# A change to a kernel

A Trainium2 kernel in raw Bass. Each change is traced through the code before it is run; then its result is given, and at the end why.

## The inputs

From the reference program:

~~~python
D_MODEL = 1024
BATCH = 1
SEQ = 128
DEPTH = 2
DEC_BATCH = 1
DEC_SEQ = 512
PAST_LEN = 128
GRID_W = 64
HEAD_DIM = 64
A_HEADS = 8
A_KV_HEADS = 2
WINDOW = 128
ATTN_BLOCK = 128
B_HEADS = 4
CONV_W = 5
GDN_CHUNK = 64
C_HEADS = 4
HGRN_CHUNK = 64
D_A = A_HEADS * HEAD_DIM
D_KV = A_KV_HEADS * HEAD_DIM
D_B = B_HEADS * HEAD_DIM
D_C = C_HEADS * HEAD_DIM
D_MIX = D_A + D_B + D_C
D_IN = (D_A + 2 * D_KV) + (4 * D_B + 4 * B_HEADS) + 5 * D_C
D_FF = 2816
N_EXPERTS = 8
TOP_K = 2
EXPERT_FF = 1024
ROPE_THETA = 10000.0
NORM_EPS = 1e-5
MASK_VALUE = -1e30
TINY = 1e-30
F32 = jnp.float32
kernel_name = 'hybrid_flow_backbone_step'
~~~

The reference program's inputs, by name, type and shape:

~~~text
x_prompt: float32 [1, 128, 1024]
x_sample: float32 [1, 512, 1024]
cache_k: float32 [1, 2, 128, 2, 64]
cache_v: float32 [1, 2, 128, 2, 64]
state_gdn: float32 [1, 2, 2, 4, 64, 64]
state_hgrn: float32 [1, 2, 2, 4, 64, 64]
c: float32 [1, 1024]
c_ctx: float32 [1024]
w_mod: float32 [2, 1024, 6144]
b_mod: float32 [2, 6144]
w_in: float32 [2, 1024, 3088]
conv_w: float32 [2, 5, 768]
attn_sink: float32 [2, 8]
gdn_a_log: float32 [2, 2, 4]
gdn_dt_bias: float32 [2, 2, 4]
gdn_norm_w: float32 [2, 64]
hgrn_lb: float32 [2, 2, 256]
hgrn_norm_w: float32 [2, 64]
w_out: float32 [2, 1024, 1024]
ln_g: float32 [2, 2, 1024]
ln_b: float32 [2, 2, 1024]
ffn_w1: float32 [1, 1024, 2816]
ffn_w3: float32 [1, 1024, 2816]
ffn_w2: float32 [1, 2816, 1024]
moe_router: float32 [1, 1024, 8]
moe_router_b: float32 [1, 8]
moe_w1: float32 [1, 8, 1024, 1024]
moe_w3: float32 [1, 8, 1024, 1024]
moe_w2: float32 [1, 8, 1024, 1024]
~~~

## The kernel

This version passes the check below. Parts that the changes do not touch are left out, as marked.

~~~python
from contextlib import ExitStack
import numpy as np
import concourse.bass as bass
from concourse import mybir
ALU = mybir.AluOpType
ACT = mybir.ActivationFunctionType
F32 = mybir.dt.float32
F16 = mybir.dt.float16
AX_X = mybir.AxisListType.X
P = 128
D = 1024
KT = D // P
LAT = 512
CTX = 128
NT = LAT + CTX
TT = NT // P
DEPTH = 2
HD = 64
# ... lines 19 to 22 left out
CONV = 5
PADW = NT + 6
CVW = NT + 2
SLAB = 256
LEV = 7
NEAR = [0, 1, 2, 3, 4, 7]
UNITS = 20
SLOTS = 4
# ... lines 31 to 39 left out
          ("mk", 2 * 8 * P), ("rev", 2 * P), ("am", 5 * P), ("tie", 64), ("mean", 1), ("tile", 17), ("cos", LAT), ("sin", LAT),
          ("zero", D), ("near", 2 * 6 * 32)]
CONST_AT = {}
_at = 0
for _n, _w in _WIDTH:
    CONST_AT[_n] = (_at, _w)
    _at += _w
NCONST = _at
# ... lines 48 to 72 left out
    mk = np.zeros((P, 8, P))
# ... lines 74 to 83 left out
    mk = np.stack([mk, mk[::-1, :, ::-1]], 1)[:, :, NEAR].reshape(4, 32, 2, 6, 4, 32)
# ... lines 85 to 87 left out
    before = np.where(b >= a, 0.0, -1e30)
    after = np.where(b <= a, 0.0, -1e30)
# ... lines 90 to 94 left out
def chunk(d, n):
    return 4 if n == 4 else (n if d == 0 else 3 - n)
def cv_col(c):
    return c * P + (2 if c == 4 else 0)
# ... lines 99 to 108 left out
def psum_plan():
# ... lines 110 to 113 left out
    for l in range(DEPTH):
# ... lines 115 to 119 left out
        for x in range(len(units)):
# ... lines 121 to 125 left out
            if x:
                j.append("O" + units[x - 1])
            if l == 0 and x % 2:
# ... lines 129 to 139 stand in the diff
            j += [f"0:E{u + 1}"] if u + 1 < UNITS else []
            j += [f"1:hk{n + 1}"] if x == 1 and n < 4 else []
            j += [f"2:A{u}", f"3:B{u}"]
# ... lines 143 to 155 left out
    plan, turns, base, turn = {}, [0] * SLOTS, {}, 0
    for n, name in enumerate(names):
        for l, at in loops.items():
            if n == at:
                base[l] = list(turns)
        slot = turn % SLOTS
# ... lines 162 to 189 left out
        for l, at in loops.items():
# ... lines 191 to 207 left out
def backbone_kernel(nc, x_prompt, x_sample, cache_k, cache_v, state_gdn, state_hgrn, c, c_ctx, w_mod, b_mod, w_in,
# ... lines 209 to 211 left out
    PS, PS_BASE = psum_plan()
    WP, WP_BASE, WNAMES, SPLIT, SPLIT_BASE = weight_plan()
# ... lines 214 to 220 left out
    with ctx:
# ... lines 222 to 227 left out
        def over(name, shape, at, dt=F32):
            return nc.alloc_sbuf_tensor_at(name, shape, dt, offset=at)
        ADDR = {}
# ... lines 231 to 235 left out
        arena = sb("arena", [P, KT * NT + 5 * NT])
        extra = sb("extra", [P, 2560])
        PADN, CVN = 6 * PADW, 6 * CVW
        mix = sb("mix", [P, PADN + CVN + 6 * NT + TT * 768])
        wbuf = sb("wbuf", [P, 3, 2048])
        va = sb("va", [P, TT, P])
        cachek = sb("cachek", [P, P])
# ... lines 243 to 247 left out
        SG = sb("SG", [P, 4, P])
# ... lines 249 to 278 left out
        yb = [over("yb0", [P, D], ADDR["modrow"]), over("yb1", [P, D], SPARE)]
        sgate = over("sgate", [P, 2, 256], SPARE + 4096)
        aT = over("aT", [P, 3, 512], ADDR["va"], F16)
# ... lines 282 to 287 stand in the diff
        yg = over("yg", [P, 2, TT, D], ADDR["arena"] + 49152)
        slot_i = over("slot_i", [P, 2, 8], ADDR["gates"] + 512, mybir.dt.int32)
# ... lines 290 to 292 left out
        def mem(t, at, *shape):
            v = t[:, at:at + int(np.prod(shape))]
            if len(shape) == 2:
                return v.rearrange("p (a b) -> p a b", a=shape[0])
            if len(shape) == 3:
                return v.rearrange("p (a b c) -> p a b c", a=shape[0], b=shape[1])
            return v
# ... lines 300 to 306 left out
        ident, blk, rot, am, tie = (cst(n) for n in ("ident", "blk", "rot", "am", "tie"))
# ... lines 308 to 312 left out
        hg, mk, rev = cst("hg", 2, 8), cst("mk", 2, 8), cst("rev", 2)
        inc = hg[:, :, 7]
# ... lines 315 to 325 stand in the diff
        lfd = mem(mix, PADN + CVN + 6 * NT, TT * 512)
        iv = mem(mix, PADN + CVN + 6 * NT + TT * 512, TT, 256)
# ... lines 328 to 333 left out
        counts, tiles, firsts, ends, slotf, tilef = (mem(rts, 936 + 12 * i, n) for i, n in
# ... lines 335 to 348 left out
        lf2 = mem(arena, 0, TT * 512)
        sqb = mem(arena, 0, 4, CVW)
# ... lines 351 to 361 stand in the diff
        AH = [mem(arena, 6656, 8, P), mem(mix, 0, 8, P)]
        QB = [mem(arena, 7680, 4, P), mem(mix, 1024, 4, P)]
        KK = [mem(extra, 0, 2, 256), mem(mix, 1536, 2, 256)]
        KTt = [mem(extra, 512, 4, P), mem(mix, 2048, 4, P)]
        KD = [mem(extra, 1024, 2, 256), mem(mix, 2560, 2, 256)]
# ... lines 367 to 373 stand in the diff
        lbrow = mem(extra, 0, 2, 512)
        rows = mem(extra, 1024, 3, P)
        LA, BETA, ZA, SP, BG, EGL, GC, EGC = (gates[:, i] for i in range(8))
        w_full = [sem(f"w_full{i}") for i in range(3)]
        ps_full = [sem(f"ps_full{i}") for i in range(SLOTS)]
        ps_free = [sem(f"ps_free{i}") for i in range(SLOTS)]
        sg = {n: sem(n) for n in (
            "act_chain dve_chain pool_chain "
            "tab_in x_in rope_in cache_in state_in out_done yt_out rows_clear s_clear w_hi w_lo wr_hi wr_ready "
            "w_scaled mod_ready x_ready hi_ready oa_hi oa_lo om_hi om_lo a_hi a_lo "
            "siluc_ready lb_in lb_exp h_ready pad_zero conv_done conv_silu rope_ready sm_in sm_exp prob_ready "
# ... lines 385 to 391 stand in the diff
        st_full = [sem(f"st_full{i}") for i in range(3 * MQ)]
        xg_in = [sem(f"xg_in{i}") for i in range(2)]
# ... lines 394 to 407 left out
        class Lane:
            def __init__(self, eng, chain):
                self.eng, self.chain, self.made, self.took = eng, chain, {}, {}
            def do(self, ins, to=None):
                s = to or self.chain
                self.made[s] = self.made.get(s, 0) + 1
                ins.then_inc(sg[s], 1)
                self.eng.wait_ge(sg[s], self.made[s])
            def need(self, s, n=1):
                self.took[s] = self.took.get(s, 0) + n
                self.eng.wait_ge(sg[s], self.took[s])
            def full(self, job):
                slot, turn = PS[job]
                self.eng.wait_ge(ps_full[slot], turn + 1)
                return ps[:, slot]
            def free(self, ins, job):
                slot, turn = PS[job]
                ins.then_inc(ps_free[slot], 1)
                self.eng.wait_ge(ps_free[slot], turn + 1)
            def done(self, job):
                slot, turn = PS[job]
                self.eng.wait_ge(ps_free[slot], turn + 1)
        def wpiece(slot, n=256):
# ... lines 431 to 439 left out
        def split_parts(what):
            region, n, _ = split_of(what)
            return parts(region[:, 0:KT * n], KT, n)
        def heads_of(state, f):
# ... lines 444 to 453 stand in the diff
            return P - 1 if d == 0 else 0
        xo = [(x_sample, t * P) for t in range(4)] + [(x_prompt, 0)]
# ... lines 456 to 465 left out
        def _(sp):
            sp.dma_start(const[:, :], table[:, 0:NRES]).then_inc(sg["tab_in"], 16)
            for t in range(TT):
                src, r = xo[t]
                sp.dma_start(xin[:, t, :], src[0, r:r + P, :]).then_inc(sg["x_in"], 16)
            last = [None] * 3
            def freed(slot):
# ... lines 473 to 475 left out
                if what == "ffn":
                    sp.wait_ge(sg["w_lo"], SPLIT_BASE[l] + 3 * (SLABS[l] - 1) + slot + 1)
                elif what.startswith("mod"):
                    bank, turn = PS[f"{l}.mp{what[3:]}"]
                    sp.wait_ge(ps_full[bank], turn + 1)
                else:
                    sp.wait_ge(sg["w_lo"], SPLIT[f"{l}.{what}"] + 1)
            def fetch(name):
                slot, turn = WP[name]
# ... lines 485 to 487 left out
                dst = wpiece(slot)
# ... lines 489 to 496 left out
                elif what.startswith("wo"):
                    src = w_out[l][:, int(what[2]) * 256:int(what[2]) * 256 + 256]
# ... lines 499 to 508 left out
                for o, i in parts:
                    sp.dma_start(o, i).then_inc(w_full[slot], 64 // len(parts))
            def slab(l, w1, w3, w2, i):
                for slot, src, dst in ((0, w1, wpiece(0)), (1, w3, wpiece(1)),
                                       (2, w2, wbuf[:, 2, :].rearrange("p (t n) -> p t n", t=2))):
                    sp.wait_ge(sg["w_lo"], i * 3 + (SPLIT_BASE[l] + slot - 2))
                    sp.dma_start(dst, src).then_inc(w_full[slot], 64)
            for l in range(DEPTH):
                lo = 0 if l == 0 else WNAMES.index("1.qa0")
                for name in WNAMES[lo:WNAMES.index(f"{l}.wo3") + 1]:
                    if name == "0.wo0":
# ... lines 520 to 525 stand in the diff
                            sp.wait_ge(sg["out_done"], OUTS * l)
                        else:
                            sp.wait_ge(sg["s_clear"], 1)
                        for S, st in ((SG, state_gdn), (SH, state_hgrn)):
                            for f in range(2):
                                sp.dma_start(diag(S, f), heads_of(st[0, l], f)).then_inc(sg["state_in"], 16)
# ... lines 532 to 545 left out
            def stage(e, s, p, fresh=None):
                sp.dma_start(staged(s, p), expert(e, s, p), cond=fresh).then_inc(st_full[3 * (s % MQ) + p], 16)
            slot, turn = PS["1.wo7"]
            sp.wait_ge(ps_full[slot], turn + 1)
# ... lines 550 to 552 left out
            sp.wait_ge(sg["tiles_ready"], 1)
            owner, fresh = {}, {}
            for s in range(MS):
                if s + 4 < MS:
# ... lines 557 to 560 left out
                    for p in range(2):
                        sp.wait_ge(sg["m_lo13"], 2 * s + p + 1)
                        stage(bass.ds(owner[j], 1), s + 4, p, fresh[j])
                if 4 <= s + 1 < MS:
                    sp.wait_ge(sg["m_lo2"], s - 2)
# ... lines 566 to 571 left out
            for t in range(TT):
                sp.dma_start(xr[:, t, :], x1_rows[t * P:(t + 1) * P, :]).then_inc(sg["xr_in"], 16)
            for t in range(TT):
                sp.wait_ge(sg["lnb_ready"], t + 1)
                dst, r = yo[t]
                sp.dma_start(dst[0, r:r + P, :], yg[:, 0, t, :]).then_inc(sg["yt_out"], 16)
            sp.wait_ge(sg["yt_out"], 16 * TT)
            sp.wait_ge(sg["out_done"], OUTS * DEPTH)
        @block.gpsimd
        def _(pool):
# ... lines 582 to 588 left out
            def lower(l, what):
                L.need("w_hi")
                _, n, _ = split_of(what)
                L.do(g.tensor_tensor(split_parts(what)[1], wpiece(WP[f"{l}.{what}"][0], n), split_parts(what)[0],
                                     ALU.subtract), "w_lo")
            for l in range(DEPTH):
# ... lines 595 to 599 left out
                pool.dma_start(mem(arena, 4096, 2 * LAT), table[:, NRES:NRES + 2 * LAT]).then_inc(sg["rope_in"], 16)
                pool.dma_start(cachek[:, :], cache_k[0, l].rearrange("t g d -> t (g d)")).then_inc(sg["cache_in"], 16)
# ... lines 602 to 610 left out
                L.need("conv_silu")
                L.need("lf_ready")
# ... lines 613 to 644 stand in the diff
                    for d in range(2):
                        L.do(g.tensor_tensor(lp[n % 2][1][:, d], lf[:, chunk(d, n), d * 256:(d + 1) * 256],
# ... lines 647 to 674 left out
                for S, dst in ((SG, new_sg), (SH, new_sh)):
                    for f in range(2):
                        pool.dma_start(heads_of(dst[0, l], f), diag(S, f)).then_inc(sg["out_done"], 16)
# ... lines 678 to 709 left out
            def rows_of(j):
                pool.dma_start(xg[:, j % 2, :], xs_rows[j * P:(j + 1) * P, :]).then_inc(xg_in[j % 2], 16)
# ... lines 712 to 738 left out
        def _(act):
            L = Lane(act, "act_chain")
            a = nc.scalar
            def copy(dst, src, job=None, scale=1.0):
                ins = a.activation(dst, src, ACT.Copy, scale=scale)
                L.free(ins, job) if job else L.do(ins)
# ... lines 745 to 793 left out
            for l in range(DEPTH):
# ... lines 795 to 881 left out
                for t in range(TT):
                    s = L.full(J(f"kv{t}"))
                    copy(ktok[:, t, :], s[:, 0:256])
                    copy(vtok[:, t, :], s[:, 256:512], J(f"kv{t}"))
# ... lines 886 to 907 stand in the diff
                    for d in range(2):
                        L.do(a.activation(lp[n % 2][0][:, d], lf[:, chunk(d, n), d * 256:(d + 1) * 256], ACT.Copy),
# ... lines 910 to 1108 left out
        def _(dve):
            L = Lane(dve, "dve_chain")
            v_ = nc.vector
            def tt(o, x, y, op, to=None, job=None):
                ins = v_.tensor_tensor(o, x, y, op)
                L.free(ins, job) if job else L.do(ins, to)
            def ts(o, x, s1, op0, s2=None, op1=ALU.bypass, to=None, job=None):
                ins = v_.tensor_scalar(o, x, s1, s2, op0, op1)
                L.free(ins, job) if job else L.do(ins, to)
            def stt(o, x, s, y, op0, op1, to=None, job=None):
                ins = v_.scalar_tensor_tensor(out=o, in0=x, scalar=s, in1=y, op0=op0, op1=op1)
                L.free(ins, job) if job else L.do(ins, to)
# ... lines 1121 to 1165 left out
            for l in range(DEPTH):
# ... lines 1167 to 1258 left out
                def update(S, slot, weight, job, n, tile):
                    for d in range(2):
                        cc = chunk(d, n) * P
                        tt(hT[:, tile:tile + 2, cc:cc + P], hT[:, tile:tile + 2, cc:cc + P],
                           slot[:, d * 256:d * 256 + 256].rearrange("p (r i) -> p r i", r=2), ALU.add)
                    if n == 3:
                        L.free(v_.memset(S[:, :, :], 0.0), job)
                        return
                    for f in range(2):
                        r0, r1 = f * HD, (f + 1) * HD
                        for x in range(4):
                            stt(S[r0:r1, x, r0:r1], S[r0:r1, x, r0:r1], weight(f, x)[r0:r1],
# ... lines 1271 to 1302 stand in the diff
                def weigh_q(u):
                    n, x = divmod(u, 4)
                    d, r = divmod(x, 2)
                    cc = chunk(d, n) * P
# ... lines 1307 to 1315 left out
                def collect(n):
# ... lines 1317 to 1323 left out
                    tt(A[:, 0:3], A[:, 0:3], A[:, 3:6], ALU.add)
                    tt(A[:, 0], A[:, 0], A[:, 1], ALU.add)
# ... lines 1326 to 1332 stand in the diff
                for u in range(UNITS):
                    n, x = divmod(u, 4)
# ... lines 1335 to 1358 left out
                for t in range(4):
                    L.need("r_ready")
                    at = 2 * P + (t // 2) * 2 + l
# ... lines 1362 to 1472 left out
        def _(pe):
            L = Lane(pe, None)
            mm_, tr_ = nc.tensor.matmul, nc.tensor.transpose
            def open_(job):
                slot, turn = PS[job]
                if turn:
                    pe.wait_ge(ps_free[slot], turn)
                return ps[:, slot]
            def close(ins, job):
                ins.then_inc(ps_full[PS[job][0]], 1)
# ... lines 1483 to 1486 left out
            def mm(o, w, x, first=True, last=True):
                return mm_(o, w, x, start=first, stop=last, skip_group_check=True)
            def wide(s, w, x, first, last):
                mm(s[:, 0:LAT], w, x[:, 0:LAT], first, last)
                return mm(s[:, LAT:NT], w, x[:, LAT:NT], first, last)
# ... lines 1492 to 1535 left out
            for l in range(DEPTH):
# ... lines 1537 to 1629 left out
                for t in range(TT):
                    s = open_(J(f"kv{t}"))
                    cc = cv_col(t)
# ... lines 1633 to 1640 left out
                close(ins, J("gate"))
                if l == 0:
# ... lines 1643 to 1725 stand in the diff
                    if (l, n) == (0, 0):
                        L.need("hg_ready")
# ... lines 1728 to 1960 left out
    for i, shape in enumerate(_OUTS):
# ... lines 1962 to 1965 left out
~~~

## The check

Each version is built for the chip and then run in the instruction-level simulator with its race detector on. The run must end, and the outputs must be finite and agree with the reference within bounds. A version can fail by a data race, a semaphore race, a deadlock, NaN or inf, wrong values, a read of memory that it has not written, or a refusal by the build. The simulator fills memory that was never written with NaN and refuses most reads of bytes that still belong to an earlier tile. The race detector takes semaphore waits and drains, with what follows from them, as order. Queue order serves between TensorE's matmuls and transposes, except in the row-tile case below; on another engine it does not order a compute instruction's write after an earlier compute instruction's read, whatever the distance. It also counts as data races, when nothing orders them, two engines on one PSUM bank and 32-partition quadrant, reads included; two matmuls from different row tiles of one tiling mode into one bank and quadrant; and two Pool instructions in which different Q7 cores both read or both write the same 16 partitions, the cores being counted from each operand's start partition. A wait on an engine's compute instruction covers its earlier compute instructions. Most reads of SBUF or PSUM bytes last written under another tensor's name are refused, padding included.

## Change 1, to the kernel above

~~~diff
--- before.py
+++ after.py
@@ -129,11 +129,13 @@
                 j.append("*mt" + str(x // 2))
         j.append("O" + units[-1])
         j += [f"l2{t}" for t in range(4)] + [f"kv{t}" for t in range(TT)] + ["gate"]
-        for n in range(5):
-            j += [f"grow{n}", f"brow{n}", f"G{n}", f"KQ{n}"]
-            for v in range(LEV):
-                j += [f"W{n}_{v}"] + ([f"T{n}__{v}"] if 0 < v < LEV - 1 else []) + ([f"TT{n}_{v}"] if v else [])
-            j += [f"uw{n}", f"vn{n}", f"gs{n}"]
+        j += ["1:grow0", "1:rf0", "2:G0", "2:KQ0"]
+        for n in range(6):
+            a, c, s = n + 1 < 5, n < 5, n > 0
+            j += [f"0:c{n}"] * c + [f"1:grow{n + 1}"] * a + [f"0:w{n}_1"] * c + [f"3:vn{n - 1}"] * s
+            j += [f"0:t{n}_1"] * c + [f"1:rf{n + 1}"] * a + [f"0:w{n}_2"] * c + [f"3:gs{n - 1}"] * s
+            j += [f"0:t{n}_2"] * c + [f"2:G{n + 1}"] * a + [f"0:w{n}_3", f"0:t{n}_3"] * c + [f"2:KQ{n + 1}"] * a
+            j += [f"0:{x}{n}_{v}" for v in (4, 5, 6) for x in "wt"] * c + [f"3:uw{n}"] * c
         j += ["1:hk0", "0:E0"]
         for u in range(UNITS):
             n, x = divmod(u, 4)
@@ -282,6 +284,7 @@
         aval = over("aval", [P, 2, 256], ADDR["va"] + 3072)
         a16 = over("a16", [P, 2, 2, 256], ADDR["lbt"], F16)
         id16 = over("id16", [P, P], ADDR["revb"], F16)
+        nearb = over("nearb", [P, 384], ADDR["cachek"])
         rts = over("rts", [P, 1024], ADDR["SG"])
         rowg = over("rowg", [P, 5, D], ADDR["arena"])
         xr = over("xr", [P, TT, D], ADDR["arena"] + 24576)
@@ -315,11 +318,7 @@
         pad = mem(mix, 0, 6, PADW)
         ktok = mem(mix, 0, TT, 256)
         vtok = mem(mix, TT * 256, TT, 256)
-        kd = mem(mix, 2 * TT * 256, 8, HD)
-        qg = mem(mix, 2 * TT * 256 + 512, 4, P)
         cv = mem(mix, PADN, 6, CVW)
-        u_b = mem(mix, PADN + 4 * CVW, 8, HD)
-        wT_b = mem(mix, PADN + 4 * CVW + 512, 4, P)
         gbc = mem(mix, PADN + CVN, 4, NT)
         qc = mem(mix, PADN + CVN + 4 * NT, 2, NT)
         lf = mem(mix, PADN + CVN + 6 * NT, TT, 512)
@@ -351,11 +350,21 @@
         rsb = [mem(arena, 4 * CVW + CVW * i, CVW) for i in range(2)]
         osq = mem(arena, 0, 4, NT)
         orb = [mem(arena, 4 * NT, NT), mem(extra, 0, NT)]
-        EG, DM, LT, T_, Tt, Wb, AT = [mem(arena, 1024 * i, 8, P) for i in range(7)]
-        vb = mem(arena, 7168, 8, HD)
-        kbg = mem(arena, 7680, 8, HD)
-        CS = [mem(extra, 1024 * i, 8, P) for i in range(2)]
-        vnew = mem(extra, 2048, 8, HD)
+        LT = [mem(arena, 1024 * i, 8, P) for i in range(2)]
+        AT = [mem(arena, 2048 + 1024 * i, 8, P) for i in range(2)]
+        DM, KQ = mem(arena, 4096, 8, P), mem(arena, 5120, 8, P)
+        CS = mem(arena, 6144, 5, 8 * 32)
+        LTc = mem(arena, 7424, 2, 4, 32)
+        Wc, W5 = mem(arena, 7680, 8, 32), mem(arena, 7936, 4, 32)
+        TT2 = mem(extra, 0, 2, 8, 32)
+        T64, W6 = mem(extra, 512, 8, 64), mem(extra, 1024, 4, 64)
+        vnew, kb = mem(extra, 1536, 8, HD), mem(extra, 2048, 4, P)
+        wflat = wbuf[:, :, :].rearrange("p a b -> p (a b)")
+        qg = [mem(wflat, 512 * i, 4, P) for i in range(2)]
+        kd, vb, kbg, u_b = ([mem(wflat, 1024 * j + 512 * i, 8, HD) for i in range(2)] for j in range(1, 5))
+        wT_b = [mem(wflat, 5120 + 512 * i, 4, P) for i in range(2)]
+        EGf = mem(mix, 2 * TT * 256, 4, P)
+        ebg = [mem(mix, 2 * TT * 256 + 512 + 4 * i, 4) for i in range(2)]
         Eb = [mem(arena, 1024 * i, 8, P) for i in range(3)]
         QE = [mem(arena, 3072 + 896 * i, 7, P) for i in range(2)]
         KE = [mem(arena, 4864 + 896 * i, 7, P) for i in range(2)]
@@ -367,7 +376,7 @@
         RV = mem(extra, 1536, 2, 256)
         lp = [parts(mem(extra, 2048, 512), 2, 256), parts(mem(mix, 3072, 512), 2, 256)]
         AC = [mem(mix, 3584 + 1536 * i, 6, 8, 32) for i in range(2)]
-        near = mem(mix, 6656, 2, 6, 32)
+        near = mem(nearb, 0, 2, 6, 32)
         ebl = [mem(mix, 7040 + 4 * i, 4) for i in range(3)]
         hg16 = modrow[:, :].bitcast(F16).rearrange("p (d v i) -> p d v i", d=2, v=8)
         rev16 = revb[:, :].bitcast(F16).rearrange("p (d i) -> p d i", d=2)
@@ -385,7 +394,7 @@
             "f_in f_ln lf_ready l2_sq l2_r l2_ready ab_in ab_exp la_ready g_ready "
             "eg_ready dm_in dm_exp vk_ready cs_ready t_ready "
             "hg_ready lp_hi lp_lo kk_exp kk_ready kd_ready qe_ready ke_ready ah_ready o_zero o_sq r_ready o_ready "
-            "near_in ah_clear z_ready sq_ready rstd_ready xn_ready v_in v_exp "
+            "near_in ltc_ready cs0_ready at_ready t64_clear t64_ready tt_ready t5_act t6_act ah_clear z_ready sq_ready rstd_ready xn_ready v_in v_exp "
             "g2_out zero_in id_ready x1_first x1_out picked_ready slots_ready tiles_ready gates_ready xs_out "
             "m_hi13 m_lo13 m_hi2 m_lo2 m_xt m_xhi m_xlo m_up m_silu m_act m_ahi m_alo m_turn m_at "
             "m_down m_yact m_ydve row_in xr_in yg_in mix_ready lnv_ready lnr_ready lnx_ready lng_ready lnb_ready").split()}
@@ -444,10 +453,10 @@
             return state.rearrange("d (r f) k v -> f k (d r) v", f=2)[f]
         def diag(S, f):
             return S[f * HD:(f + 1) * HD, :, f * HD:(f + 1) * HD]
-        def per_half(v, f):
-            return v[:, 4 * f:4 * f + 4].rearrange("p (d r) i -> p d r i", d=2)
         def per_dir(v, d):
-            return v.rearrange("p (f e r) i -> p f e r i", f=2, e=2)[:, :, d]
+            return v[:, 4 * d:4 * d + 4].rearrange("p (f r) i -> p f r i", f=2)
+        def early(d, p):
+            return (64 * p, 64 * p + 32) if d == 0 else (64 * p + 32, 64 * p)
         def gate_of(v, d, c):
             return v[:, d, 4 * c:4 * c + 4].rearrange("p (r f) -> p f r", r=2)
         def last_row(d):
@@ -520,6 +529,9 @@
                         blank = table[:, CONST_AT["zero"][0]:CONST_AT["zero"][0] + D]
                         for j in range(MT):
                             sp.dma_start(xs_rows[j * P:(j + 1) * P, :], blank).then_inc(sg["zero_in"], 16)
+                    if name == f"{l}.wo0":
+                        slot, turn = PS[f"{l}.gs4"]
+                        sp.wait_ge(ps_full[slot], turn + 1)
                     fetch(name)
                     if name == f"{l}.kv":
                         if l:
@@ -613,32 +625,44 @@
                 L.do(g.tensor_tensor(sqb, cv[:, 0:4, :], cv[:, 0:4, :], ALU.mult), "l2_sq")
                 L.need("g_ready")
                 L.done(f"{l}.kv4")
-                for n in range(5):
-                    if n:
-                        L.done(f"{l}.gs{n - 1}")
+                L.do(g.memset(T64, 0.0), "t64_clear")
+                def scaled(n):
+                    if n >= 2:
+                        L.full(f"{l}.uw{n - 2}")
+                        L.full(f"{l}.gs{n - 2}")
                     for d in range(2):
                         cc = chunk(d, n)
                         for dst, src, sc in ((vb, vtok, BETA), (kbg, ktok, BG), (kd, ktok, EGL)):
-                            L.do(g.tensor_tensor(per_dir(dst, d), src[:, cc].rearrange("p (r f j) -> p f r j", r=2, f=2),
+                            L.do(g.tensor_tensor(per_dir(dst[n % 2], d),
+                                                 src[:, cc].rearrange("p (r f j) -> p f r j", r=2, f=2),
                                                  gate_of(sc, d, cc).unsqueeze(3).broadcast_to([P, 2, 2, HD]), ALU.mult))
                     L.need("eg_ready")
-                    for f in range(2):
-                        r0, r1 = f * HD, (f + 1) * HD
-                        for d in range(2):
-                            cc = cv_col(chunk(d, n))
-                            L.do(g.tensor_tensor(qg[r0:r1, 2 * d:2 * d + 2, :], cv[r0:r1, 0:2, cc:cc + P],
-                                                 EG[r0:r1, f * 4 + 2 * d:f * 4 + 2 * d + 2, :], ALU.mult),
-                                 "vk_ready" if f and d else None)
-                    L.done(f"{l}.G{n}")
-                    for v in range(LEV):
-                        if v == 2:
-                            L.need("t_ready")
-                        if v > 2:
-                            L.done(f"{l}.TT{n}_{v - 2}")
-                        for f in range(2):
-                            L.do(g.tensor_tensor(per_half(CS[v % 2], f), per_half(LT, f),
-                                                 mk[:, :, v].unsqueeze(2).broadcast_to([P, 2, 2, P]), ALU.mult),
-                                 "cs_ready" if f else None)
+                    for d in range(2):
+                        cc = cv_col(chunk(d, n))
+                        L.do(g.tensor_copy(ebg[n % 2][:, 2 * d:2 * d + 2], EGf[:, 2 * d:2 * d + 2, last_row(d)]))
+                        L.do(g.tensor_tensor(qg[n % 2][:, 2 * d:2 * d + 2, :], cv[:, 0:2, cc:cc + P],
+                                             EGf[:, 2 * d:2 * d + 2, :], ALU.mult), "vk_ready" if d else None)
+                def attend(n):
+                    L.done(f"{l}.KQ{n}")
+                    if n >= 2:
+                        L.full(f"{l}.gs{n - 2}")
+                    L.do(g.tensor_tensor(AT[n % 2], DM, KQ, ALU.mult), "at_ready")
+                scaled(0)
+                attend(0)
+                for n in range(5):
+                    L.need("ltc_ready")
+                    if n:
+                        L.full(f"{l}.w{n - 1}_4")
+                    for v in range(1, 5):
+                        L.do(g.tensor_tensor(CS[:, v].rearrange("p (d m i) -> p d m i", d=2, m=4), LTc,
+                                             near[:, :, v].unsqueeze(2).broadcast_to([P, 2, 4, 32]), ALU.mult), "cs_ready")
+                    if n < 4:
+                        scaled(n + 1)
+                        attend(n + 1)
+                    L.done(f"{l}.t{n}_4")
+                    for b in range(4):
+                        r = slice(32 * b, 32 * b + 32)
+                        L.do(g.tensor_copy(LT[n % 2][r, :, r], TT2[r, 1]), "tt_ready" if b == 3 else None)
                 L.done(f"{l}.gs4")
                 def lower_gates(n):
                     L.need("lp_hi")
@@ -886,22 +910,69 @@
                 s = L.full(J("gate"))[:, 0:80].rearrange("p (d k n) -> p d k n", d=2, k=2)
                 L.do(a.activation(EGC, s[:, :, 0], ACT.Exp))
                 L.do(a.activation(EGL, s[:, :, 1], ACT.Exp), "v_exp")
-                for n in range(5):
-                    if n:
-                        L.done(J(f"gs{n - 1}"))
-                    s = L.full(J(f"grow{n}"))
-                    L.do(a.activation(EG, s.rearrange("p (m i) -> p m i", m=8), ACT.Exp), "eg_ready")
+                act.dma_start(near.rearrange("p d v i -> p (d v i)"),
+                              table[:, CONST_AT["near"][0]:NCONST]).then_inc(sg["near_in"], 16)
+                def decay(n):
                     L.need("dm_in")
                     L.do(a.activation(DM, DM, ACT.Exp), "dm_exp")
-                    for v in range(1, LEV):
-                        j = J(f"W{n}_{v}")
-                        copy(Wb, L.full(j).rearrange("p (m i) -> p m i", m=8), j)
+                def rows_of(n):
+                    j = J(f"rf{n}")
+                    if n:
+                        act.wait_ge(sg["vk_ready"], 5 * l + n)
+                    L.do(a.activation(EGf, L.full(j)[:, 0:512].rearrange("p (m i) -> p m i", m=4), ACT.Exp), "eg_ready")
+                def products(n):
+                    j = J(f"KQ{n}")
+                    if n:
+                        act.wait_ge(sg["at_ready"], 5 * l + n)
+                    copy(KQ.rearrange("p (d f r) i -> p f d (r i)", d=2, f=2),
+                         L.full(j).rearrange("p (f d i) -> p f d i", f=2, d=2), j)
+                def negate(dst, j, m):
+                    s = L.full(j)[:, 0:m * dst.shape[2]].rearrange("p (m i) -> p m i", m=m)
+                    L.free(a.activation(dst, s, ACT.Copy, scale=-1.0), j)
+                rows_of(0)
+                decay(0)
+                products(0)
+                for n in range(5):
+                    L.done(J(f"G{n}"))
+                    if n:
+                        act.wait_ge(sg["cs_ready"], 4 * (5 * l + n))
+                    for b in range(4):
+                        r = slice(32 * b, 32 * b + 32)
+                        L.do(a.activation(LTc.rearrange("p d m i -> p (d m) i")[r], LT[n % 2][r, :, r], ACT.Copy),
+                             "ltc_ready" if b == 3 else None)
+                    if n < 4:
+                        decay(n + 1)
+                    negate(Wc, J(f"w{n}_1"), 8)
+                    if n < 4:
+                        rows_of(n + 1)
+                    negate(Wc, J(f"w{n}_2"), 8)
+                    negate(Wc, J(f"w{n}_3"), 8)
+                    if n < 4:
+                        products(n + 1)
+                    negate(Wc, J(f"w{n}_4"), 8)
+                    L.done(J(f"t{n}_4"))
+                    if n == 0:
+                        L.need("t64_clear")
+                    for d in range(2):
+                        for b in range(2):
+                            r = slice(64 * d + 32 * b, 64 * d + 32 * b + 32)
+                            L.do(a.activation(T64[r, 4 * d:4 * d + 4, 32 * b:32 * b + 32], TT2[r, 0, 4 * d:4 * d + 4], ACT.Copy),
+                                 "t64_ready" if (d, b) == (1, 1) else None)
+                    negate(W5, J(f"w{n}_5"), 4)
+                    s = L.full(J(f"t{n}_5")).rearrange("p (m i) -> p m i", i=32)
+                    for p in range(2):
+                        e, z = early(1, p)
+                        L.do(a.activation(LT[n % 2][e:e + 32, 4:8, z:z + 32], s[e:e + 32, 0:4], ACT.Copy))
+                    L.do(a.activation(T64[64:96, 4:8, 32:64], s[64:96, 16:20], ACT.Copy), "t5_act")
+                    negate(W6, J(f"w{n}_6"), 4)
+                    s = L.full(J(f"t{n}_6"))[:, 0:256].rearrange("p (m i) -> p m i", m=4)
+                    L.do(a.activation(LT[n % 2][64:128, 4:8, 0:64], s[64:128], ACT.Copy), "t6_act")
                     s = L.full(J(f"uw{n}"))
-                    copy(u_b, s[:, 0:512].rearrange("p (m i) -> p m i", m=8))
-                    copy(wT_b, s[:, 512:1024].rearrange("p (m i) -> p m i", m=4), J(f"uw{n}"))
+                    if n >= 2:
+                        L.done(J(f"vn{n - 2}"))
+                    copy(u_b[n % 2], s[:, 0:512].rearrange("p (m i) -> p m i", m=8))
+                    copy(wT_b[n % 2], s[:, 512:1024].rearrange("p (m i) -> p m i", m=4), J(f"uw{n}"))
                 L.done(J("gs4"))
-                act.dma_start(near.rearrange("p d v i -> p (d v i)"),
-                              table[:, CONST_AT["near"][0]:NCONST]).then_inc(sg["near_in"], 16)
                 def upper_gates(n):
                     if n >= 2:
                         act.wait_ge(sg["kd_ready"], 5 * l + n - 1)
@@ -1271,32 +1342,84 @@
                                 slot[r0:r1, 512 + x * HD:512 + (x + 1) * HD], ALU.mult, ALU.add,
                                 job=job if (f, x) == (1, 3) else None)
                 L.need("o_zero")
-                for n in range(5):
-                    s = L.full(J(f"grow{n}")).rearrange("p (m i) -> p m i", m=8)
-                    L.need("eg_ready")
+                wide = lambda j: L.full(J(j)).rearrange("p (m i) -> p m i", m=8)
+                both = lambda v: v.rearrange("p (d m) i -> p d m i", d=2)
+                near_of = lambda v: near[:, :, v].unsqueeze(2).broadcast_to([P, 2, 4, 32])
+                def differences(n):
+                    s = wide(f"grow{n}")
+                    if n:
+                        dve.wait_ge(sg["at_ready"], 5 * l + n)
                     for d in range(2):
                         gg = gate_of(GC, d, chunk(d, n)).unsqueeze(3).broadcast_to([P, 2, 2, P])
                         tt(per_dir(DM, d), per_dir(s, d), gg, ALU.subtract, job=J(f"grow{n}") if d else None)
-                    ts(DM, DM, 0.0, ALU.min, to="dm_in")
+                    for d in range(2):
+                        w = am[:, (1 + 2 * d) * P:(2 + 2 * d) * P].unsqueeze(1).broadcast_to([P, 4, P])
+                        stt(DM[:, 4 * d:4 * d + 4], DM[:, 4 * d:4 * d + 4], 0.0, w, ALU.min, ALU.add, to="dm_in" if d else None)
+                def beta_keys(n):
+                    s = L.full(J(f"rf{n}"))[:, 512:1024].rearrange("p (m i) -> p m i", m=4)
+                    dve.wait_ge(sg["eg_ready"], 5 * l + n + 1)
+                    for d in range(2):
+                        cc = cv_col(chunk(d, n))
+                        tt(kb[:, 2 * d:2 * d + 2], cv[:, 2:4, cc:cc + P], s[:, 2 * d:2 * d + 2], ALU.mult,
+                           job=J(f"rf{n}") if d else None)
+                def system(n):
                     L.need("dm_exp")
-                    for f in range(2):
-                        tt(per_half(DM, f), per_half(DM, f), inc.unsqueeze(2).broadcast_to([P, 2, 2, P]), ALU.mult)
-                    eight = lambda j: L.full(J(j)).rearrange("p (m i) -> p m i", m=8)
-                    tt(LT, DM, eight(f"brow{n}"), ALU.mult, job=J(f"brow{n}"))
-                    tt(LT, LT, eight(f"G{n}"), ALU.mult, job=J(f"G{n}"))
-                    tt(AT, DM, eight(f"KQ{n}"), ALU.mult, job=J(f"KQ{n}"))
-                    idb = ident.unsqueeze(1).broadcast_to([P, 8, P])
-                    tt(T_, idb, eight(f"W{n}_0"), ALU.subtract, job=J(f"W{n}_0"))
-                    tt(Tt, idb, CS[0], ALU.subtract, to="t_ready")
-                    for v in range(1, LEV):
-                        if v < LEV - 1:
-                            tt(T_, T_, eight(f"T{n}__{v}"), ALU.subtract, job=J(f"T{n}__{v}"))
-                        tt(Tt, Tt, eight(f"TT{n}_{v}"), ALU.subtract, job=J(f"TT{n}_{v}"))
-                    L.done(J(f"uw{n}"))
-                    s = L.full(J(f"vn{n}"))
-                    tt(vnew, u_b, s[:, 0:512].rearrange("p (m i) -> p m i", m=8), ALU.subtract, job=J(f"vn{n}"))
-                    update(SG, L.full(J(f"gs{n}")), lambda f, x: EG[:, f * 4 + x, last_row(x // 2):last_row(x // 2) + 1],
-                           J(f"gs{n}"), n, 4)
+                    if n >= 2:
+                        L.full(J(f"uw{n - 2}"))
+                    s = L.full(J(f"G{n}")).rearrange("p (f d r i) -> p d f r i", f=2, d=2, r=2)
+                    for d in range(2):
+                        tt(per_dir(LT[n % 2], d), per_dir(DM, d), s[:, d], ALU.mult, job=J(f"G{n}") if d else None)
+                def add(n, v):
+                    j = J(f"t{n}_{v}")
+                    flat = TT2.rearrange("p a m i -> p (a m i)")
+                    tt(flat, flat, L.full(j)[:, 0:512], ALU.add, job=j)
+                dve.wait_ge(sg["near_in"], 16 * (l + 1))
+                differences(0)
+                beta_keys(0)
+                system(0)
+                for n in range(6):
+                    if n < 5:
+                        L.need("ltc_ready")
+                        tt(CS[:, 0].rearrange("p (d m i) -> p d m i", d=2, m=4), LTc, near_of(0), ALU.mult, to="cs0_ready")
+                    if n < 4:
+                        differences(n + 1)
+                    if n < 5:
+                        j = J(f"c{n}")
+                        if n:
+                            L.full(J(f"t{n - 1}_5"))
+                            dve.wait_ge(sg["tt_ready"], 5 * l + n)
+                            dve.wait_ge(sg["t64_ready"], 5 * l + n)
+                        s = L.full(j)[:, 0:256].rearrange("p (m i) -> p m i", m=8)
+                        tt(both(TT2[:, 0]), near_of(5), both(s), ALU.subtract, job=j)
+                        tt(both(TT2[:, 1]), near_of(5), CS[:, 0].rearrange("p (d m i) -> p d m i", d=2, m=4), ALU.subtract,
+                           to="t_ready")
+                    if n:
+                        j = J(f"vn{n - 1}")
+                        tt(vnew, u_b[(n - 1) % 2], L.full(j)[:, 0:512].rearrange("p (m i) -> p m i", m=8), ALU.subtract, job=j)
+                    if n < 5:
+                        add(n, 1)
+                    if n < 4:
+                        beta_keys(n + 1)
+                    if n < 5:
+                        add(n, 2)
+                    if n:
+                        j = J(f"gs{n - 1}")
+                        update(SG, L.full(j), lambda f, y: ebg[(n - 1) % 2][:, y:y + 1], j, n - 1, 4)
+                    if n < 4:
+                        system(n + 1)
+                    if n == 5:
+                        break
+                    add(n, 3)
+                    add(n, 4)
+                    j = J(f"t{n}_5")
+                    s = L.full(j).rearrange("p (m i) -> p m i", i=32)
+                    for p in range(2):
+                        e, z = early(0, p)
+                        L.do(v_.tensor_copy(LT[n % 2][e:e + 32, 0:4, z:z + 32], s[e:e + 32, 0:4]))
+                    L.free(v_.tensor_copy(T64[32:64, 0:4, 0:32], s[32:64, 16:20]), j)
+                    j = J(f"t{n}_6")
+                    s = L.full(j)[:, 0:256].rearrange("p (m i) -> p m i", m=4)
+                    L.free(v_.tensor_copy(LT[n % 2][0:64, 0:4, 64:128], s[0:64]), j)
                 def keys(n):
                     L.need("kk_exp")
                     ts(KK[n % 2], KK[n % 2], -1.0, ALU.mult, 1.0, ALU.add, to="kk_ready")
@@ -1326,7 +1449,6 @@
                     for b in range(4):
                         r = slice(32 * b, 32 * b + 32)
                         tt(AH[n % 2][r, :, r], A[r, 0], A[r, 2], ALU.add, to="ah_ready" if b == 3 else None)
-                dve.wait_ge(sg["near_in"], 16 * (l + 1))
                 L.need("ah_clear")
                 keys(0)
                 weigh_q(0)
@@ -1643,83 +1765,169 @@
                     pe.wait_ge(sg["state_in"], 64)
                 else:
                     pe.wait_ge(sg["state_in"], 128)
-                problems = [(f, d, r) for f in range(2) for d in range(2) for r in range(2)]
+                problems = [(d, f, r) for d in range(2) for f in range(2) for r in range(2)]
+                paired = [(d, f, r) for r in range(2) for d, f in ((0, 0), (1, 1), (0, 1), (1, 0))]
                 L.done(J("gate"))
-                for n in range(5):
-                    def gate_row(v, d, r, f):
-                        at = 4 * chunk(d, n) + 2 * r + f
-                        return v[:, d, at:at + 1].broadcast_to([P, P])
-                    def at(m):
-                        return slice(m * P, (m + 1) * P)
+                def at(m, w=P):
+                    return slice(m * w, (m + 1) * w)
+                def grow(n):
                     s = open_(J(f"grow{n}"))
-                    for m, (f, d, r) in enumerate(problems):
-                        ins = mm(s[:, at(m)], gate_row(LA, d, r, f), inc[:, d])
+                    for m, (d, f, r) in enumerate(problems):
+                        c = 4 * chunk(d, n) + 2 * r + f
+                        ins = mm(s[:, at(m)], LA[:, d, c:c + 1].broadcast_to([P, P]), inc[:, d])
                     close(ins, J(f"grow{n}"))
-                    s = open_(J(f"brow{n}"))
-                    for m, (f, d, r) in enumerate(problems):
-                        ins = mm(s[:, at(m)], gate_row(BETA, d, r, f), ident)
-                    close(ins, J(f"brow{n}"))
-                    for job, first_tile in ((J(f"G{n}"), 2), (J(f"KQ{n}"), 0)):
-                        s = open_(job)
-                        for m, (f, d, r) in enumerate(problems):
-                            cc = cv_col(chunk(d, n))
-                            r0, r1 = f * HD, (f + 1) * HD
-                            ins = mm(s[:, at(m)], cv[r0:r1, 2 + r, cc:cc + P], cv[r0:r1, first_tile + r, cc:cc + P])
-                        close(ins, job)
-                    L.need("cs_ready")
-                    s = open_(J(f"W{n}_0"))
+                def row_factors(n):
+                    s = open_(J(f"rf{n}"))
+                    for i, (v, w) in enumerate(((LA, None), (BETA, ident))):
+                        for x in range(4):
+                            d, r = divmod(x, 2)
+                            for f in range(2):
+                                c = 4 * chunk(d, n) + 2 * r + f
+                                ins = mm(s[f * HD:(f + 1) * HD, i * 512 + x * P:i * 512 + (x + 1) * P],
+                                         v[:, d, c:c + 1].broadcast_to([P, HD]), inc[:, d] if w is None else w)
+                    close(ins, J(f"rf{n}"))
+                def gram(n, job):
+                    if job == "G":
+                        L.done(J(f"rf{n}"))
+                    s = open_(J(f"{job}{n}"))
+                    for d, f, r in paired:
+                        cc = cv_col(chunk(d, n))
+                        h = slice(f * HD, (f + 1) * HD)
+                        ins = mm(s[:, at(4 * f + 2 * d + r)], cv[h, 2 + r, cc:cc + P],
+                                 kb[h, 2 * d + r] if job == "G" else cv[h, r, cc:cc + P])
+                    close(ins, J(f"{job}{n}"))
+                def tiles(s, at_, lhs, rhs):
                     for m in range(8):
-                        ins = mm(s[:, at(m)], CS[0][:, m], ident)
-                    close(ins, J(f"W{n}_0"))
-                    for v in range(1, LEV):
-                        L.need("cs_ready")
-                        if v == 1:
-                            L.need("t_ready")
-                        else:
-                            L.done(J(f"TT{n}_{v - 1}"))
-                        s = open_(J(f"W{n}_{v}"))
-                        for m in range(8):
-                            ins = mm(s[:, at(m)], CS[v % 2][:, m], T_[:, m])
-                        close(ins, J(f"W{n}_{v}"))
-                        L.done(J(f"W{n}_{v}"))
-                        if v < LEV - 1:
-                            s = open_(J(f"T{n}__{v}"))
-                            for m in range(8):
-                                ins = mm(s[:, at(m)], Tt[:, m], Wb[:, m])
-                            close(ins, J(f"T{n}__{v}"))
-                        s = open_(J(f"TT{n}_{v}"))
-                        for m in range(8):
-                            ins = mm(s[:, at(m)], Wb[:, m], Tt[:, m])
-                        close(ins, J(f"TT{n}_{v}"))
-                    L.need("vk_ready")
-                    L.done(J(f"TT{n}_{LEV - 1}"))
-                    s = open_(J(f"uw{n}"))
-                    for m, (f, d, r) in enumerate(problems):
-                        mm(s[:, m * HD:(m + 1) * HD], Tt[:, m], vb[:, m])
-                        x = 2 * d + r
-                        ins = mm(s[f * HD:(f + 1) * HD, 512 + x * P:512 + (x + 1) * P], kbg[:, m], Tt[:, m])
-                    close(ins, J(f"uw{n}"))
+                        for b in range(4):
+                            r = slice(32 * b, 32 * b + 32)
+                            ins = mm(s[r, at_ + 32 * m:at_ + 32 * m + 32], lhs[r, 32 * m:32 * m + 32], rhs(r, m))
+                    return ins
+                def new_values(n):
+                    if n < 0:
+                        return
                     L.done(J(f"uw{n}"))
-                    s = open_(J(f"vn{n}"))
                     if n:
                         L.done(J(f"gs{n - 1}"))
-                    for x in range(4):
-                        for f in range(2):
-                            m = f * 4 + x
-                            ins = mm(s[:, m * HD:(m + 1) * HD], wT_b[:, x], SG[:, x, f * HD:(f + 1) * HD])
+                    s = open_(J(f"vn{n}"))
+                    for m, (d, f, r) in enumerate(problems):
+                        x = 2 * d + r
+                        ins = mm(s[:, at(m, HD)], wT_b[n % 2][:, x], SG[:, x, f * HD:(f + 1) * HD])
                     close(ins, J(f"vn{n}"))
+                def outputs(n):
+                    if n < 0:
+                        return
                     L.done(J(f"vn{n}"))
-                    L.done(J(f"KQ{n}"))
+                    pe.wait_ge(sg["at_ready"], 5 * l + n + 1)
                     s = open_(J(f"gs{n}"))
                     for x in range(4):
-                        mm(s[:, at(x)], SG[:, x], qg[:, x], True, False)
+                        d, r = divmod(x, 2)
+                        mm(s[:, at(x)], SG[:, x], qg[n % 2][:, x], True, False)
                         for f in range(2):
-                            mm(s[f * HD:(f + 1) * HD, at(x)], vnew[:, f * 4 + x], AT[:, f * 4 + x], False, True)
+                            m = 4 * d + 2 * f + r
+                            mm(s[f * HD:(f + 1) * HD, at(x)], vnew[:, m], AT[n % 2][:, m], False, True)
                     for x in range(4):
+                        d, r = divmod(x, 2)
                         for f in range(2):
-                            ins = mm(s[f * HD:(f + 1) * HD, 512 + x * HD:512 + (x + 1) * HD], kd[:, f * 4 + x],
-                                     vnew[:, f * 4 + x])
+                            m = 4 * d + 2 * f + r
+                            ins = mm(s[f * HD:(f + 1) * HD, 512 + x * HD:512 + (x + 1) * HD], kd[n % 2][:, m], vnew[:, m])
                     close(ins, J(f"gs{n}"))
+                flat = lambda v: v.rearrange("p m i -> p (m i)")
+                def widen(n, v):
+                    j = J(f"w{n}_{v}")
+                    L.need("cs_ready")
+                    if v == 1:
+                        L.need("t_ready")
+                    else:
+                        L.done(J(f"t{n}_{v - 1}"))
+                    close(tiles(open_(j), 0, CS[:, v], lambda r, m: TT2[r, 0, m]), j)
+                def turned(n, v):
+                    j = J(f"t{n}_{v}")
+                    L.done(J(f"w{n}_{v}"))
+                    s = open_(j)
+                    tiles(s, 0, flat(TT2[:, 1]), lambda r, m: Wc[r, m])
+                    close(tiles(s, 256, flat(Wc), lambda r, m: TT2[r, 1, m]), j)
+                grow(0)
+                row_factors(0)
+                gram(0, "G")
+                gram(0, "KQ")
+                for n in range(6):
+                    more = n < 4
+                    if n == 5:
+                        new_values(4)
+                        outputs(4)
+                        break
+                    Tt = LT[n % 2]
+                    L.need("cs0_ready")
+                    close(tiles(open_(J(f"c{n}")), 0, CS[:, 0], lambda r, m: ident[r, r]), J(f"c{n}"))
+                    if more:
+                        grow(n + 1)
+                    widen(n, 1)
+                    new_values(n - 1)
+                    turned(n, 1)
+                    if more:
+                        row_factors(n + 1)
+                    widen(n, 2)
+                    outputs(n - 1)
+                    turned(n, 2)
+                    if more:
+                        gram(n + 1, "G")
+                    widen(n, 3)
+                    turned(n, 3)
+                    if more:
+                        gram(n + 1, "KQ")
+                    widen(n, 4)
+                    turned(n, 4)
+                    j = J(f"w{n}_5")
+                    L.done(J(f"t{n}_4"))
+                    s = open_(j)
+                    for m in range(4):
+                        for p in range(2):
+                            for d in range(2):
+                                e, z = early(d, p)
+                                ins = mm(s[z:z + 32, 32 * m:32 * m + 32], Tt[e:e + 32, 4 * d + m, z:z + 32],
+                                         TT2[e:e + 32, 0, 4 * d + m])
+                    close(ins, j)
+                    L.done(j)
+                    j = J(f"t{n}_5")
+                    s = open_(j)
+                    for m in range(4):
+                        for p in range(2):
+                            for d in range(2):
+                                e, z = early(d, p)
+                                ins = mm(s[e:e + 32, 32 * m:32 * m + 32], W5[z:z + 32, m], TT2[z:z + 32, 1, 4 * d + m])
+                    for m in range(4):
+                        for d in range(2):
+                            e, z = early(d, d)
+                            ins = mm(s[z:z + 32, 512 + 32 * m:544 + 32 * m], TT2[z:z + 32, 1, 4 * d + m], W5[z:z + 32, m])
+                    close(ins, j)
+                    L.done(j)
+                    L.need("t5_act")
+                    L.need("t64_ready")
+                    L.need("tt_ready")
+                    j = J(f"w{n}_6")
+                    s = open_(j)
+                    for m in range(4):
+                        for d in range(2):
+                            e, z = (0, 64) if d == 0 else (64, 0)
+                            ins = mm(s[z:z + 64, 64 * m:64 * m + 64], Tt[e:e + 64, 4 * d + m, z:z + 64], T64[e:e + 64, 4 * d + m])
+                    close(ins, j)
+                    L.done(j)
+                    j = J(f"t{n}_6")
+                    s = open_(j)
+                    for m in range(4):
+                        for d in range(2):
+                            e, z = (0, 64) if d == 0 else (64, 0)
+                            ins = mm(s[e:e + 64, 64 * m:64 * m + 64], W6[z:z + 64, m], Tt[z:z + 64, 4 * d + m, z:z + 64])
+                    close(ins, j)
+                    L.need("vk_ready")
+                    L.done(j)
+                    L.need("t6_act")
+                    s = open_(J(f"uw{n}"))
+                    for m, (d, f, r) in enumerate(problems):
+                        mm(s[:, at(m, HD)], Tt[:, m], vb[n % 2][:, m])
+                        x = 2 * d + r
+                        ins = mm(s[f * HD:(f + 1) * HD, 512 + x * P:512 + (x + 1) * P], kbg[n % 2][:, m], Tt[:, m])
+                    close(ins, J(f"uw{n}"))
                 def keys(n):
                     L.need("kk_ready")
                     L.need("lp_lo")
~~~

### Trace

1. Hunks in order.
- `psum_plan`: the gated-delta jobs get fixed slots: 0 for `c`, `w`, `t`; 1 for `grow`, `rf`; 2 for `G`, `KQ`; 3 for `vn`, `gs`, `uw`.
- `nearb`: 384 floats placed at `ADDR["cachek"]`.
- The old `kd`, `qg`, `u_b`, `wT_b` views are removed from `mix`.
- New arena and extra views appear. `qg`, `kd`, `vb`, `kbg`, `u_b`, `wT_b` become pairs inside `wbuf`; `EGf` and the pair `ebg` go into `mix`.
- `near` moves into `nearb`, and nine semaphores are added.
- `per_half` goes, `per_dir` is redefined, `early` is new.
- SP waits for `gs4` before fetching `wo0`.
- Pool gets `scaled`, `attend`, the `CS` masks and the diagonal copies.
- ACT gets `decay`, `rows_of`, `products`, `negate` and block copies; the `near` DMA moves earlier.
- DVE gets a pipelined loop of six trips; its late `near_in` wait moves forward.
- PE gets 32- and 64-wide tile matmuls, software pipelined.

2. Slot order. Plan, slot 3 at n=1: `vn0`, `gs0`, `uw1`. PE at n=1: `new_values(0)` after `widen(1,1)`, `outputs(0)` after `widen(1,2)`, then `uw1`. Slot 0 runs c, w1, t1, up to w6, t6 in both. Slot 1 runs `grow0`, `rf0`, `grow1`, `rf1`; slot 2 runs `G0`, `KQ0`, `G1`, `KQ1`. Trip 5 holds only `vn4` and `gs4` on both sides. The turn numbers agree.

3. Do different row tiles meet in one bank and quadrant? `tiles` reads rows 32b and writes rows 32b, so each quadrant has one row tile. In `w_5`, d=0 sends rows 0 and 64 to quadrants 1 and 3, and d=1 sends rows 32 and 96 to quadrants 0 and 2. `t_5` reverses that at columns 0 to 127; its second part starts at column 512, the next bank. `gram` contracts 64 rows, with f=0 at columns 0 to 511 and f=1 from 512. `w_6` and `t_6` have one source half per output half. Within each job all are disjoint.

4. Do two engines share a bank and quadrant? `rf`: ACT reads columns 0 to 511, DVE 512 to 1023, separate banks. `t_5`: ACT reads partitions 32 and 96 in bank 0 and 64:96 in bank 1; DVE reads 0 and 64 in bank 0 and 32:64 in bank 1. `t_6`: ACT takes 64:128 and DVE 0:64. DVE frees these, and PE also waits `L.need("t5_act")` before `w_6` and `L.need("t6_act")` before `uw`, so no half is overwritten early.

5. `DM`, `KQ`, `AT`. `differences(n)` waits `at_ready` at 5l+n, so `attend(n-1)` has finished with `DM`. `products(n)` waits for the same value before writing `KQ`. `attend(n)` waits `L.done(KQ{n})`, an ACT increment after `decay(n)`, and `L.full(gs{n-2})` before reusing `AT[n % 2]`, whose reader is PE's `gs{n-2}`. That reader is PE, so the full count is the right one here.

6. `LTc` and `CS`. ACT rewrites `LTc` after `cs_ready` reaches 4*(5l+n), four Pool masks per trip, and after `L.done(G{n})`, which DVE posts after its `CS[:, 0]` of trip n-1. Pool rewrites `CS[:, 1:5]` after `L.full(w{n-1}_4)`, PE's last reader. `TT2` is rewritten after `t{n-1}_5` full, `tt_ready` and `t64_ready`, which covers PE, Pool and ACT readers.

7. `T64` is cleared by Pool, and ACT takes `t64_clear` at n=0 before the first block copy. The off-diagonal quarter (rows 32:64, columns 0:32 for d=0; rows 64:96, columns 32:64 for d=1) is written before PE's `w_6`; the other quarter keeps its zeros. No unwritten byte is read.

8. `wbuf` reuse. Pool's `vb`, `kbg` and `kd` writes follow `L.done(f"{l}.kv4")`. SP waits `ps_full` of `gs4` before fetching `wo0`, and PE is the last reader of `kd` and `qg`. The order of WNAMES is left out, so earlier fetches cannot be counted here. Neighbours of `cachek` under `nearb` are left out too.

9. Pool's `scaled(n)` for n of at least 2 waits only on PE: `L.full(uw{n-2})` and `L.full(gs{n-2})`. Who reads each pair it overwrites? `vb` and `kbg` are read by `uw{n-2}`, `kd` and `qg` by `gs{n-2}`, all PE. But `ebg` is written by `g.tensor_copy(ebg[n % 2][:, 2 * d:2 * d + 2], EGf[...])` and read by DVE: `update(SG, L.full(j), lambda f, y: ebg[(n - 1) % 2][:, y:y + 1], ...)`. Does anything make Pool wait for DVE?

10. Run it at n=1. Pool calls `scaled(2)`, writing `ebg[0]`. DVE at n=1 calls `update` for tile 0, reading `ebg[0]` in eight `stt` instructions. Both start from the same event: `gs0` full. Pool then does six products, waits `eg_ready` and writes `ebg[0]`.

11. Could `eg_ready` carry the missing order? Its third increment in a layer comes from ACT's `rows_of(2)`, which waits `rf2` full and `vk_ready` at 5l+2, that is `scaled(1)`. PE issues `rf2` after `turned(1,1)`; its slot was freed by `differences(2)`. On DVE the trip reads: `differences(2)`, `c1`, `vn0`, `add(1,1)`, `beta_keys(2)`, `add(1,2)`, `update`. `beta_keys(2)` itself waits for that `eg_ready`, so it fires before `update`. It gives no cover.

12. Other Pool waits before the write are `ltc_ready` of trip 1 (after `G1` freed, DVE trip 0), `w0_4` and `uw0`, all older than `update`. DVE frees `gs0` only at the last `stt`; Pool's `L.full` watches `ps_full`, not `ps_free`. In the removed code Pool did use `L.done(gs{n-1})`. So write and read of `ebg[0]` are unordered. At n=2, `scaled(3)` against the update of tile 1 repeats it with `ebg[1]`; at n=3, `scaled(4)` against tile 2. Tile 3 takes the memset path and reads nothing.

13. Deadlock? At n=1 Pool waits `gs0`, which PE posts after `w1_2`; that needs `cs_ready`, already given, and `t1_1`, freed by DVE. `attend(2)` needs `KQ2`, which PE issues after `t1_3` with no need of Pool's later work. No cycle appears.

14. Weighing: PSUM, slot turns and masks hold in the printed lines. The `ebg` pair lacks an order between DVE's read and Pool's rewrite, in both layers and on every schedule as an ordering matter. The forecast is a data race in SBUF on `ebg`, first at n=1 of layer 0.

Verdict before the run: it fails with a data race (chance of passing: 4 in 100).

### Result

The version failed with a data race.

~~~text
RaceCondition: Single-core race (core 0)
WRITE(mix_54) without proper synchronization with prior op READ(mix_54) which is DVE instruction #353, but this WRITE is only synchronized with DVE instructions through #347.
Prior Instruction I-8072 : DVE TensorScalarPtr wait:S[dve_chain]>=216 out=[dt.float32@SG_63_set:[[512, 64], [1, 64]]] in=[dt.float32@SG_63_set:[[512, 64], [1, 64]], dt.float32@mix_54_set+3072:[[15408, 64], [1, 1]], dt.float32@ps_set+3584:[[4096, 64], [1, 64]]] op0=AluOpType.mult reverse0=False op1=AluOpType.add reverse1=False apply_transpose=False is_tensor_scalar_addr=False is_scalar_tensor_tensor=True is_tensor_tensor_scan=False negate_second_output=False  update:S[dve_chain]++1
Current Instruction I-2366 :  PL TensorCopy wait:S[eg_ready]>=3 out=[dt.float32@mix_54_set+3072:[[15408, 128], [1, 2]]] in=[dt.float32@mix_54_set+2687:[[15408, 128], [128, 2]]]  update:S[pool_chain]++1
~~~

## Trying a fix

Steps 9 to 12 found it: `mix_54_set+3072` is `ebg[0]`, read by DVE I-8072 and rewritten by Pool I-2366 at `eg_ready>=3`. In `scaled`, Pool must await DVE's `ps_free` for `gs{n-2}`, which also covers PE. `attend` protects only PE's `AT` read, so its `L.full` stays.

~~~diff
--- before.py
+++ after.py
@@ -630,5 +630,5 @@
                     if n >= 2:
                         L.full(f"{l}.uw{n - 2}")
-                        L.full(f"{l}.gs{n - 2}")
+                        L.done(f"{l}.gs{n - 2}")
                     for d in range(2):
                         cc = chunk(d, n)
~~~

The last `stt` frees `gs{n-2}` after every `ebg` read, and DVE took its full count first, so PE's reads stay covered. DVE reaches `update(n-2)` using `vk_ready` and `at_ready` from the previous `scaled` and `attend`, so no cycle appears. The next slot 3 increment, for `uw`, follows the counted ones. A fault hidden behind the first, in left-out weight fetches or the neighbours of `cachek`, is the main risk. Chance of passing: 77 in 100.

The patched version passed the check.

The run confirms that `L.done` orders Pool's rewrite after DVE's reads, and that no deadlock or second fault shows in the simulator; the patched version was not run on a chip. It cures the fault. It gives up the overlap of the `vb`, `kbg` and `kd` products with `update` of tile n-2. Keeping `L.full` there and placing `L.done` before the `ebg` copy would also supply the order; that placement was not run.

## Why change 1 failed

Rule, from the check's text: a write after another engine's read must be ordered after that read by semaphore waits or drains, directly or by what follows from them. Before the change the decay came from `EG`, which ACT rewrote only after `L.done(J(f"gs{n - 1}"))`.

A chip would be at risk too: the Trainium skill's overview says that engines run in parallel and that unsynchronised access to the same memory is a real hazard. Pool could replace tile 0's decay with tile 2's while the state is being updated; this was not run.

The trace in hindsight. The forecast before the run was right, by the true cause: steps 9 to 12 reach it, and step 12 names the distinction between `ps_full` and `ps_free` that decides it.

Step 1 is false in one count: "nine semaphores are added". The new names are `ltc_ready`, `cs0_ready`, `at_ready`, `t64_clear`, `t64_ready`, `tt_ready`, `t5_act` and `t6_act`, eight in all. Step 9 is too strong in saying that `scaled(n)` waits only on PE: it also waits on ACT through `L.need("eg_ready")`, which steps 10 and 11 take up.

Step 8 left open the weight order and the neighbours of `cachek`, which rest on left-out lines. The patched version's pass settles both for the check. It also bears out steps 3, 4 and 13, no bank conflict and no deadlock, in the simulator only.

To carry over. When a change double-buffers several operands behind one wait, list the reader engine of each buffer. A count that PE raises when its result is full does not cover a small side buffer that DVE reads while consuming that result.
